# A change to a kernel

A Trainium2 kernel in raw Bass. Each change is traced through the code before it is run; then its result is given, and at the end why.

## The inputs

From the reference program:

~~~python
D_MODEL = 1024
BATCH = 1
SEQ = 512
DEPTH = 1
DEC_BATCH = 1
DEC_SEQ = 2048
PAST_LEN = 128
N_MEM = 256
BRANCH_W = 512
N_BRANCH = 3
EPS = 1e-6
GLA_HEADS = 4
GLA_DK = 64
GLA_DV = 128
GLA_RANK = 16
GLA_TAU = 16.0
GLA_CHUNK = 64
GLA_Q = GLA_HEADS * GLA_DK
GLA_V = GLA_HEADS * GLA_DV
DIFF_HEADS = 4
DIFF_HD = 64
DIFF_DV = 2 * DIFF_HD
DIFF_QK = DIFF_HEADS * 2 * DIFF_HD
DIFF_V = DIFF_HEADS * DIFF_DV
Q_BLOCK = 128
CROSS_HEADS = 4
CROSS_HD = 128
CROSS_Q = CROSS_HEADS * CROSS_HD
SPLITS = (GLA_Q, GLA_Q, GLA_V, 2 * GLA_RANK, BRANCH_W,
          DIFF_QK, DIFF_QK, DIFF_V, BRANCH_W,
          CROSS_Q, BRANCH_W, N_BRANCH * D_MODEL)
IN_COLS = GLA_Q * 2 + GLA_V + 2 * GLA_RANK + BRANCH_W + DIFF_QK * 2 + DIFF_V + BRANCH_W + CROSS_Q + BRANCH_W + N_BRANCH * D_MODEL
kernel_name = "hybrid_gla_diffattn_memxattn_encoder"
_drawn_inputs = setup_inputs
def setup_inputs(seed: int = 0) -> dict:
    key = jax.random.key(seed)
    ks = jax.random.split(key, 17)
    f32 = jnp.float32
    nrm = lambda k, s: jax.random.normal(k, s, f32)
    return {
        "x_prompt": nrm(ks[0], (BATCH, SEQ, D_MODEL)),
        "x_sample": nrm(ks[1], (DEC_BATCH, DEC_SEQ, D_MODEL)),
        "mem_prompt": nrm(ks[2], (BATCH, N_MEM, D_MODEL)),
        "mem_sample": nrm(ks[3], (DEC_BATCH, N_MEM, D_MODEL)),
        "norm_g": 1.0 + 0.02 * nrm(ks[4], (DEPTH, D_MODEL)),
        "w_in": nrm(ks[5], (DEPTH, D_MODEL, IN_COLS)) * D_MODEL ** -0.5,
        "gla_gate_w2": nrm(ks[6], (DEPTH, 2, GLA_RANK, GLA_Q)) * GLA_RANK ** -0.5,
        "gla_gate_b": 0.1 * nrm(ks[7], (DEPTH, 2, GLA_Q)),
        "gla_norm_g": 1.0 + 0.02 * nrm(ks[8], (DEPTH, GLA_DV)),
        "diff_lambda": 0.1 * nrm(ks[9], (DEPTH, 4, DIFF_HD)),
        "diff_norm_g": 1.0 + 0.02 * nrm(ks[10], (DEPTH, DIFF_DV)),
        "mem_norm_g": 1.0 + 0.02 * nrm(ks[11], (DEPTH, D_MODEL)),
        "w_mem_kv": nrm(ks[12], (DEPTH, D_MODEL, 2 * CROSS_Q)) * D_MODEL ** -0.5,
        "w_branch": nrm(ks[13], (DEPTH, N_BRANCH, BRANCH_W, D_MODEL)) * BRANCH_W ** -0.5,
        "w_out": nrm(ks[14], (DEPTH, D_MODEL, D_MODEL)) * D_MODEL ** -0.5,
        "final_norm_g": 1.0 + 0.02 * nrm(ks[15], (D_MODEL,)),
    }
def setup_inputs(seed=0):
    import zlib
    import numpy as np
    out = dict(_drawn_inputs(seed))
    spreads = {}
    factors = {'norm_g': 3.57,
     'gla_gate_b': 4.502,
     'gla_norm_g': 8.0,
     'diff_lambda': 8.0,
     'diff_norm_g': 8.0,
     'mem_norm_g': 8.0,
     'final_norm_g': 2.859}
    for name, (base, spread) in spreads.items():
        noise = np.random.default_rng([zlib.crc32(name.encode()), seed]).standard_normal(out[name].shape)
        drawn = base * np.exp(spread * noise) if base else spread * noise
        out[name] = __import__('jax').numpy.asarray(drawn.astype(out[name].dtype))
    for name, factor in factors.items():
        out[name] = (out[name] * factor).astype(out[name].dtype)
    return out
~~~

## The kernel

This version passes the check below. Parts that the changes do not touch are left out, as marked.

~~~python
import concourse.bass as bass
from concourse import mybir
from contextlib import ExitStack
import numpy as np
FP32 = mybir.dt.float32
FP32R = mybir.dt.float32r
I32 = mybir.dt.int32
ALU = mybir.AluOpType
ACT = mybir.ActivationFunctionType
AXX = mybir.AxisListType.X
P = 128
D = 1024
KT = D // P
SEQS = (512, 2048)
TOK = sum(SEQS)
# ... lines 16 to 18 left out
CH = 512
EPS = 1e-6
LAMBDA_INIT = 0.2
H = 4
# ... lines 23 to 26 left out
W = 512
N_FEAT = 16
GQ_BLOCK, GK_BLOCK, DQ_BLOCK, DK_BLOCK, CQ_BLOCK = 0, 2, 4, 8, 12
SLOPES = [2.0 ** (-8.0 * (h + 1) / H) for h in range(H)]
ALIBI_MID = max(SEQS) - P
ALIBI_W = ALIBI_MID + max(SEQS)
LEVELS = (64, 32, 16, 8, 4, 2, 1)
class Mem:
    def __init__(self, nc, ctx, phase):
        self.nc, self.ctx, self.phase = nc, ctx, phase
        self.allocated = []
    def sb(self, name, shape, dtype=FP32):
        return self.ctx.enter_context(self.nc.sbuf_tensor(f"{self.phase}_{name}", shape, dtype))
    def ps(self, name, shape):
        return self.ctx.enter_context(self.nc.psum_tensor(f"{self.phase}_{name}", shape, FP32))
    def sem(self, name):
        s = self.nc.alloc_semaphore(f"{self.phase}_{name}")
        self.allocated.append(s)
        return s
# ... lines 46 to 51 left out
    def sems(self, name, n):
        return [self.sem(f"{name}{i}") for i in range(n)]
# ... lines 54 to 57 left out
class Chain:
    def __init__(self, engine, semaphore, base=0):
        self.engine, self.semaphore, self.base, self.n = engine, semaphore, base, 0
    def __call__(self, instruction):
        self.n += 1
        instruction.then_inc(self.semaphore, 1)
        self.engine.wait_ge(self.semaphore, self.base + self.n)
# ... lines 65 to 72 left out
def product3(pe, out, a_hi, a_lo, b_hi, b_lo, first, last):
    pe.matmul(out, a_hi, b_hi, start=first, stop=False)
    pe.matmul(out, a_hi, b_lo, start=False, stop=False)
    return pe.matmul(out, a_lo, b_hi, start=False, stop=last)
def phase_norm(nc, x_all, gains, ident_dram, hT_hi, hT_lo):
    with ExitStack() as ctx:
        m = Mem(nc, ctx, "norm")
        B = 2
# ... lines 81 to 84 left out
        ident = m.sb("ident", [P, P])
        stat = m.sb("stat", [P, B, 4])
        hi = m.sb("hi", [P, B, KT, P], FP32R)
        lo = m.sb("lo", [P, B, KT, P], FP32R)
        tp = m.ps("tp", [P, B, 2, 512])
        consts_in = m.sem("consts_in")
# ... lines 91 to 94 left out
        hi_ready = m.sem("hi_ready")
        lo_ready = m.sem("lo_ready")
# ... lines 97 to 160 left out
def phase_project(nc, name, hT_hi, hT_lo, first_token, n_chunks, w_stream, n_stream, w_narrow, w_values, featT, narrowT, values):
    with ExitStack() as ctx:
        m = Mem(nc, ctx, name)
        NV, NN = len(w_values), len(w_narrow)
        SLOTS, BANKS, TT, COLS = 2, 4, CH // P, W // P
# ... lines 166 to 168 left out
        h_hi, h_lo = (m.sb(f"h_{s}", [P, KT, CH], FP32R) for s in ("hi", "lo"))
        raw = m.sb("raw", [P, SLOTS, KT, P])
        w_hi, w_lo = (m.sb(f"w_{s}", [P, SLOTS, KT, P], FP32R) for s in ("hi", "lo"))
        wn_hi, wn_lo = (m.sb(f"wn_{s}", [P, max(NN, 1), KT, P], FP32R) for s in ("hi", "lo"))
        wv_hi, wv_lo = (m.sb(f"wv_{s}", [P, NV, KT, W], FP32R) for s in ("hi", "lo"))
# ... lines 174 to 181 left out
        stored = m.sems("stored", SLOTS)
# ... lines 183 to 191 left out
        out_slot = [(n_resident + s) % SLOTS for s in range(SLOTS)]
# ... lines 193 to 298 left out
        hi, lo = (m.sb(n, [P, B, N2], FP32R) for n in ("hi", "lo"))
# ... lines 300 to 306 left out
        hi_ready = m.sem("hi_ready")
        lo_ready = m.sem("lo_ready")
        stored = m.sems("stored", B)
# ... lines 310 to 364 left out
    for n, half in enumerate(LEVELS):
# ... lines 366 to 372 left out
        for n, half in enumerate(LEVELS):
# ... lines 374 to 376 left out
    half = LEVELS[n]
# ... lines 378 to 380 left out
def phase_gla_forward(nc, featT, L_hi_dram, L_lo_dram, v_dram, sums_dram, picked_dram, diag_dram, ident_dram,
                      o_dram, qb_dram, kb_dram, decb_dram):
    with ExitStack() as ctx:
        m = Mem(nc, ctx, "glaf")
        S, PAIRS, NL = 2, H // 2, len(LEVELS)
        GROUP = 3
        LG = 4
        qk = m.sb("qk", [P, S, 4, P])
        L_hi, L_lo = (m.sb(f"L_{s}", [P, S, 2, PAIRS, P], FP32R) for s in ("hi", "lo"))
# ... lines 390 to 394 left out
        ident = m.sb("ident", [P, P])
# ... lines 396 to 404 left out
        o_ps = m.ps("o_ps", [P, 2, 512])
        td_ps = m.ps("td_ps", [P, 2, PAIRS, P])
        t_ps, d_ps = td_ps[:, 0], td_ps[:, 1]
        consts_in = m.sem("consts_in")
        loads_started = m.sem("loads_started")
        sums_ready = m.sem("sums_ready")
        qk_in, L_in, v_in = (m.sems(n, S) for n in ("qk_in", "L_in", "v_in"))
# ... lines 412 to 417 left out
        turned = m.sem("turned")
        k_ready = m.sem("k_ready")
# ... lines 420 to 423 left out
        cleared = m.sem("cleared")
        stored = m.sems("stored", S)
# ... lines 426 to 585 left out
def phase_gla_backward(nc, v_dram, o_dram, qb_dram, kb_dram, decb_dram, gain_dram, ident_dram, oT):
    with ExitStack() as ctx:
        m = Mem(nc, ctx, "glab")
        S, PAIRS = 2, H // 2
# ... lines 590 to 598 left out
        ident = m.sb("ident", [P, P])
        stat = m.sb("stat", [P, 4, H])
        state = m.sb("state", [P, PAIRS, GV])
        out = m.sb("out", [P, S, H, P])
        o_ps = m.ps("o_ps", [P, S, 2, 512])
        d_ps = m.ps("d_ps", [P, S, 512])
        t_ps = m.ps("t_ps", [P, S, H, P])
        consts_in = m.sem("consts_in")
# ... lines 607 to 610 left out
        cleared = m.sem("cleared")
# ... lines 612 to 614 left out
        turned = m.sem("turned")
        copied = m.sem("copied")
        stored = m.sems("stored", S)
# ... lines 618 to 620 left out
        def groups(engine, body):
            for group, (j0, j1, first) in enumerate(GROUPS):
                with engine.Fori(0, (j1 - j0) // S) as i:
                    for b in range(S):
                        t0 = engine.snap((first + (j1 - j0 - 1 - b) * P) - i * (S * P))
# ... lines 626 to 664 left out
        def _(dve):
# ... lines 666 to 686 left out
            for group, (j0, j1, first) in enumerate(GROUPS):
# ... lines 688 to 690 left out
                dve.memset(state[:, :, :], 0.0).then_inc(cleared, 1)
                dve.wait_ge(cleared, group + 1)
# ... lines 693 to 696 left out
        def _(act):
            act.preload_act_table(ACT.Exp)
            def tile(n, i, b, group, t0):
                act.wait_ge(turned, n + 1)
                act.wait_ge(stored[b], i * 16)
                act.activation(out[:, b].rearrange("p h t -> p (h t)"), t_ps[:, b].rearrange("p h t -> p (h t)"), ACT.Copy).then_inc(copied, 1)
                act.wait_ge(copied, n + 1)
                act.dma_start(oT[0:H, :, bass.ds(t0, P)].rearrange("h p t -> p h t"), out[:, b]).then_inc(stored[b], 16)
            groups(act, tile)
            for b in range(S):
                act.wait_ge(stored[b], TOK // P // S * 16)
# ... lines 708 to 752 stand in the diff
        turned = m.sem("turned")
# ... lines 754 to 905 stand in the diff
            step(dve.tensor_reduce(lam[:, 0:2], lam_products[:, :, :], AXX, ALU.add))
# ... lines 907 to 950 stand in the diff
        S, HD = 2, P
        MT = N_MEM // P
        SCALE = HD ** -0.5
        kT = m.sb("kT", [P, 2, H, N_MEM])
        v = m.sb("v", [P, 2, MT, H * HD])
        q = m.sb("q", [P, S, H, P])
        p = m.sb("p", [P, S, H, N_MEM])
        pT = m.sb("pT", [P, S, MT, H, P])
        o = m.sb("o", [P, S, H, HD])
        ident = m.sb("ident", [P, P])
        stat = m.sb("stat", [P, S, 4, H])
        MAX, NEG_MAX, SUM, RSUM = range(4)
        s_ps = m.ps("s_ps", [P, H, N_MEM])
        t_ps = m.ps("t_ps", [P, 2, 2, 512])
        o_ps = m.ps("o_ps", [P, S, H, HD])
        consts_in = m.sem("consts_in")
        q_in = m.sems("q_in", S)
        scores_done = m.sem("scores_done")
        stat_steps = m.sem("stat_steps")
        max_ready = m.sem("max_ready")
        p_ready = m.sem("p_ready")
        sums_inverted = m.sem("sums_inverted")
        turned = m.sem("turned")
        pT_ready = m.sem("pT_ready")
        pv_done = m.sem("pv_done")
        scaled = m.sem("scaled")
        stored = m.sems("stored", S)
# ... lines 978 to 1018 left out
        def _(act):
            act.preload_act_table(ACT.Exp)
            def tile(n, i, b, g):
                act.wait_ge(max_ready, n + 1)
                act.wait_ge(turned, i * (2 * S))
                for h in range(H):
                    done = act.activation(p[:, b, h], s_ps[:, h], ACT.Exp, bias=stat[:, b, NEG_MAX, h:h + 1], scale=SCALE,
                                          accum_out=stat[:, b, SUM, h:h + 1])
# ... lines 1027 to 1033 left out
                act.wait_ge(scaled, n + 1)
                act.dma_start(o_dram[bass.ds(n * P, P), :], o[:, b].rearrange("p h v -> p (h v)")).then_inc(stored[b], 16)
            tiles(act, tile)
            for b in range(S):
                act.wait_ge(stored[b], TOK // P // S * 16)
        @block.vector
        def _(dve):
            def tile(n, i, b, g):
                dve.wait_ge(scores_done, n + 1)
                dve.wait_ge(scaled, i * S)
                dve.tensor_reduce(stat[:, b, MAX], s_ps[:, :, :], AXX, ALU.max).then_inc(stat_steps, 1)
                dve.wait_ge(stat_steps, n + 1)
                dve.tensor_scalar(stat[:, b, NEG_MAX], stat[:, b, MAX], -SCALE, None, ALU.mult).then_inc(max_ready, 1)
                dve.wait_ge(p_ready, n + 1)
                dve.reciprocal(stat[:, b, RSUM], stat[:, b, SUM]).then_inc(sums_inverted, 1)
                dve.wait_ge(pv_done, i * S)
                for k in range(MT):
# ... lines 1051 to 1060 stand in the diff
        ident = m.sb("ident", [P, P])
        stat = m.sb("stat", [P, 4, H])
        out = m.sb("out", [P, S, NO, H * P])
        t_ps = m.ps("t_ps", [P, S, NO, H * P])
        consts_in = m.sem("consts_in")
        o_in = m.sems("o_in", S)
        steps = m.sem("steps")
        normed = m.sem("normed")
        turned = m.sem("turned")
        copied = m.sem("copied")
        stored = m.sems("stored", S)
        block = m.block()
        n_i = TOK // P // S
        STEPS = 3 + RSQRT_STEPS
        @block.sync
# ... lines 1076 to 1086 stand in the diff
            dve.tensor_scalar(gain[:, :], gain[:, :], 1.0 - LAMBDA_INIT, None, ALU.mult).then_inc(steps, 1)
            with dve.Fori(0, n_i) as i:
                for b in range(S):
                    dve.wait_ge(o_in[b], i * (16 * NO) + 16 * NO)
                    dve.wait_ge(normed, i * S + b)
                    step = Chain(dve, steps, (i * S + b) * STEPS + 1)
                    step(dve.tensor_tensor(sq[:, :, :], o[:, b, 0], o[:, b, 0], ALU.mult))
                    step(dve.tensor_reduce(stat[:, 0], sq[:, :, :], AXX, ALU.add))
                    step(dve.tensor_scalar(stat[:, 1], stat[:, 0], 1.0 / P, EPS, ALU.mult, ALU.add))
                    rsqrt(step, dve, stat[:, 2], stat[:, 1], stat[:, 3])
                    for h in range(H):
                        done = dve.scalar_tensor_tensor(o[:, b, 0, h], o[:, b, 0, h], stat[:, 2, h:h + 1], gain[:, :], ALU.mult, ALU.mult)
                    done.then_inc(normed, 1)
        @block.tensor
        def _(pe):
            pe.wait_ge(consts_in, 32)
# ... lines 1103 to 1126 left out
def phase_merge(nc, x_all, hT_hi, hT_lo, oT, w_z, w_gb, w_o, final_gain, ident_dram, y):
    with ExitStack() as ctx:
        m = Mem(nc, ctx, "merge")
        S, NZ, NG, NO, NB, WT = 2, 12, 24, KT, 3, W // P
        UNITS, COMB, TT, NC = NZ + NG + NO, NZ + NG, CH // P, TOK // CH
        RAW = KT + WT
        h_hi, h_lo = (m.sb(f"h_{s}", [P, KT, CH], FP32R) for s in ("hi", "lo"))
        raw = m.sb("raw", [P, S, RAW, P])
        w_hi, w_lo = (m.sb(f"w_{s}", [P, S, RAW, P], FP32R) for s in ("hi", "lo"))
        o = m.sb("o", [P, S, CH])
        br_hi, br_lo = (m.sb(f"br_{s}", [P, NZ, CH], FP32R) for s in ("hi", "lo"))
        me_hi, me_lo = (m.sb(f"me_{s}", [P, KT, CH], FP32R) for s in ("hi", "lo"))
# ... lines 1139 to 1141 left out
        outT = m.sb("outT", [P, NO, CH])
# ... lines 1143 to 1145 left out
        ident = m.sb("ident", [P, P])
        stat = m.sb("stat", [P, 4, TT])
# ... lines 1148 to 1150 left out
        consts_in = m.sem("consts_in")
        h_in = m.sems("h_in", KT)
        raw_in = m.sems("raw_in", S)
        o_in = m.sems("o_in", S)
# ... lines 1155 to 1160 left out
        combined = m.sem("combined")
        steps = m.sem("steps")
        out_copied = m.sem("out_copied")
        turned = m.sem("turned")
# ... lines 1165 to 1220 left out
        def split_hi(act, c, n, s, kt, free=True):
# ... lines 1222 to 1272 left out
            def low(c, n, s, kt):
                pool.wait_ge(hi_split, c * UNITS + n + 1)
                pool.tensor_tensor(w_lo[:, s, 0:kt], raw[:, s, 0:kt], w_hi[:, s, 0:kt], ALU.subtract).then_inc(lo_split, 1)
# ... lines 1276 to 1331 left out
        def _(dve):
            dve.wait_ge(consts_in, 32)
            with dve.Fori(0, NC) as c:
# ... lines 1335 to 1345 left out
                with dve.Fori(0, NG // (S * NB)) as i:
                    for j in range(S * NB):
# ... lines 1348 to 1361 left out
                        hi = me_hi[:, bass.ds(i * S + d, 1)].rearrange("p a t -> p (a t)")
                        lo = me_lo[:, bass.ds(i * S + d, 1)].rearrange("p a t -> p (a t)")
                        step(dve.tensor_copy(hi, total[:, :]))
                        dve.tensor_tensor(lo, total[:, :], hi, ALU.subtract).then_inc(combined, 1)
                for t in range(TT):
                    dve.wait_ge(turned, c * TT + (t + 1))
                    dve.wait_ge(x_in[t], c * 16 + 16)
                    dve.tensor_tensor(x[:, t], tp[:, t % S], x[:, t], ALU.add).then_inc(added, 1)
                step = Chain(dve, steps, c * STEPS + (NZ * Z_STEPS + NO * G_STEPS))
                dve.wait_ge(squared, c * TT + TT)
                step(dve.tensor_scalar(stat[:, 1], stat[:, 0], 1.0 / D, EPS, ALU.mult, ALU.add))
                rsqrt(step, dve, stat[:, 2], stat[:, 1], stat[:, 3])
                for t in range(TT):
                    dve.scalar_tensor_tensor(x[:, t], x[:, t], stat[:, 2, t:t + 1], gain[:, :], ALU.mult, ALU.mult).then_inc(normed, 1)
def build(nc, x_all, gains, w_stream, w_glr, w_values, w_mem, w_mem_values, w2, gla_sums, gla_picked, gla_diag,
          gla_gain, alibi, slopes, lambdas, diff_gain, w_z, w_gb, w_o, final_gain, ident, y):
    def scratch(name, *shape):
        return nc.dram_tensor(f"scratch_{name}", shape, FP32, kind="Internal").ap()
    hT_hi, hT_lo = scratch("hT_hi", KT, P, ROWS), scratch("hT_lo", KT, P, ROWS)
    featT, glrT = scratch("featT", N_FEAT, P, TOK), scratch("glrT", P, TOK)
# ... lines 1382 to 1388 stand in the diff
    phase_project(nc, "proj", hT_hi, hT_lo, 0, TOK // CH, w_stream, N_FEAT, [w_glr], [w_values[0], w_values[1]],
                  featT, [glrT], [gla_v, diff_v])
    phase_project(nc, "mem", hT_hi, hT_lo, TOK, 1, w_mem, H, [], [w_mem_values], memkT, [], [mem_v])
    phase_decay(nc, glrT, w2, L_hi, L_lo)
# ... lines 1393 to 1401 stand in the diff
    np.cumsum([0, H * GK, H * GK, W, 2 * RANK, W, W, W, W, W, W, W]).tolist()))
def column_block(w, start, width=P):
    return np.ascontiguousarray(w[:, start:start + width].reshape(-1, P, width).transpose(1, 0, 2))
def blocks(w, start, n):
    return [column_block(w, start + P * j) for j in range(n)]
def on_partitions(a):
    return np.ascontiguousarray(np.broadcast_to(a, (P, *a.shape)))
def layout(x_prompt, x_sample, mem_prompt, mem_sample, norm_g, w_in, gla_gate_w2, gla_gate_b, gla_norm_g,
           diff_lambda, diff_norm_g, mem_norm_g, w_mem_kv, w_branch, w_out, final_norm_g):
    w, at = w_in[0], OFFSETS
# ... lines 1412 to 1417 left out
    slopes = np.array([[64 ** -0.5 / s, s, -s] for s in SLOPES], np.float32)
# ... lines 1419 to 1454 left out
~~~

## The check

Each version is built for the chip and then run in the instruction-level simulator with its race detector on. The run must end, and the outputs must be finite and agree with the reference within bounds. A version can fail by a data race, a semaphore race, a deadlock, NaN or inf, wrong values, a read of memory that it has not written, or a refusal by the build. The simulator fills memory that was never written with NaN and refuses most reads of bytes that still belong to an earlier tile. The race detector takes semaphore waits and drains, with what follows from them, as order. Queue order serves between TensorE's matmuls and transposes, except in the row-tile case below; on another engine it does not order a compute instruction's write after an earlier compute instruction's read, whatever the distance. It also counts as data races, when nothing orders them, two engines on one PSUM bank and 32-partition quadrant, reads included; two matmuls from different row tiles of one tiling mode into one bank and quadrant; and two Pool instructions in which different Q7 cores both read or both write the same 16 partitions, the cores being counted from each operand's start partition. A wait on an engine's compute instruction covers its earlier compute instructions. Most reads of SBUF or PSUM bytes last written under another tensor's name are refused, padding included.

## Change 1, to the kernel above

~~~diff
--- before.py
+++ after.py
@@ -708,45 +708,50 @@
 def phase_diff(nc, name, featT, v_dram, first, T, alibi_dram, slopes_dram, lambda_dram, ident_dram, o_dram):
     with ExitStack() as ctx:
         m = Mem(nc, ctx, name)
-        S, HD, TG = 2, 64, 4
+        S, HD, G, LAG = 2, 64, 4, 5
         nq, half = T // P, min(T, 1024)
-        halves, turns = T // half, T // (TG * P)
+        halves, KU = T // half, T // P // G
         SH = 2 * halves
+        HB = 2 * G // nq if nq < 2 * G else 1
+        U, BODIES = HB * nq, H // HB
         k_raw = m.sb("k_raw", [P, 2, T])
-        k_hi, k_lo = (m.sb(f"k_{s}", [P, S, 2, T], FP32R) for s in ("hi", "lo"))
+        k_hi, k_lo = (m.sb(f"k_{s}", [P, 2, T], FP32R) for s in ("hi", "lo"))
         v_raw = m.sb("v_raw", [P, nq, P])
-        v_hi, v_lo = (m.sb(f"v_{s}", [P, S, nq, P], FP32R) for s in ("hi", "lo"))
+        v_hi, v_lo = (m.sb(f"v_{s}", [P, nq, P], FP32R) for s in ("hi", "lo"))
         q_raw = m.sb("q_raw", [P, S, 2, P])
         q = m.sb("q", [P, S, 2, P], FP32R)
         table = m.sb("table", [P, 2 * T - P])
-        bias = m.sb("bias", [P, S, T])
         p = m.sb("p", [P, S, 2, T])
-        aT_hi, aT_lo = (m.sb(f"aT_{s}", [P, 2, TG, P], FP32R) for s in ("hi", "lo"))
-        o = m.sb("o", [P, S, P])
+        a = m.sb("a", [P, 2, G, T])
+        aT_hi, aT_lo = (m.sb(f"aT_{s}", [P, 2, G * P], FP32R) for s in ("hi", "lo"))
+        outT = m.sb("outT", [P, G * P])
+        o = m.sb("o", [P, 2, G, P])
         slopes = m.sb("slopes", [P, H, 3])
         lam_in = m.sb("lam_in", [P, 2, 2, HD])
         lam_products = m.sb("lam_products", [P, 2, HD])
         lam = m.sb("lam", [P, 6])
         ident = m.sb("ident", [P, P])
         stat = m.sb("stat", [P, S, 10])
-        MAX, NEG_MAX, SUM, RSUM, RATIO = 0, 2, 4, 6, 8
+        MAX, NEG_MAX, SUM, RATIO = 0, 4, 6, 8
+        inverse = m.sb("inverse", [P, 2, G, 2])
+        inverse_out = m.sb("inverse_out", [P, G])
         s_ps = m.ps("s_ps", [P, 2, 1024])
-        t_ps = m.ps("t_ps", [P, 2, TG * P])
-        o_ps = m.ps("o_ps", [P, S, 512])
+        t_ps = m.ps("t_ps", [P, 2, G * P])
+        oT_ps = m.ps("oT_ps", [P, G * P])
+        o_ps = m.ps("o_ps", [P, G, P])
         consts_in = m.sem("consts_in")
-        kv_in = m.sem("kv_in")
-        kv_free = m.sem("kv_free")
-        kv_hi = m.sem("kv_hi")
-        kv_ready = m.sem("kv_ready")
+        cleared = m.sem("cleared")
+        k_in, k_hi_ready, k_ready = (m.sem(f"k_{s}") for s in ("in", "hi_ready", "ready"))
+        v_in, v_hi_ready, v_ready = (m.sem(f"v_{s}") for s in ("in", "hi_ready", "ready"))
         q_in = m.sems("q_in", S)
-        bias_in = m.sems("bias_in", S)
         q_hi_ready = m.sem("q_hi_ready")
         q_ready = m.sem("q_ready")
         scores_done = m.sem("scores_done")
         biased = m.sem("biased")
         max_ready = m.sem("max_ready")
         p_ready = m.sem("p_ready")
-        ratio_steps = m.sem("ratio_steps")
+        inverted = m.sem("inverted")
+        ratio_ready = m.sem("ratio_ready")
         lam_steps = m.sem("lam_steps")
         lam_exp = m.sem("lam_exp")
         combined = m.sem("combined")
@@ -754,152 +759,227 @@
         hi_ready = m.sem("hi_ready")
         lo_ready = m.sem("lo_ready")
         turn_used = m.sem("turn_used")
+        outT_ready = m.sem("outT_ready")
+        inverse_taken = m.sem("inverse_taken")
+        turned_back = m.sem("turned_back")
         scaled = m.sem("scaled")
-        stored = m.sems("stored", S)
-        sp_passed, act_passed, dve_passed = (m.sem(f"{e}_passed") for e in ("sp", "act", "dve"))
-        Q0, SCORES0, BIASED0, TURNED0, LO0, USED0, SCALED0 = S, SH, SH, turns, 2, 2, S
+        stored = m.sems("stored", 2)
+        sp_passed, act_passed, dve_passed, pool_passed = (m.sem(f"{e}_passed") for e in ("sp", "act", "dve", "pool"))
+        SCORES0, BIASED0, Q0, TURNED0, LO0, USED0, COMBINED0 = SH, 2, 1, 3 * KU, 1, 1, 2
+        split_units = [u for u in range(U) if (u - LAG) % nq == 0]
         block = m.block()
         class Unit:
-            def __init__(self, h, i, j):
-                self.h, self.b = h, j % S
-                self.tile = i * S + j
-                self.n = h * nq + i * S + j
-                self.m = h * (nq // S) + i + j // S
-        def pipeline(engine, stage1, stage2, unroll_heads=False):
-            def head(h, last):
-                with engine.Fori(0, (nq - S) // S) as i:
-                    for j in range(S):
-                        stage1(Unit(h, i, j + 1))
-                        stage2(Unit(h, i, j))
-                stage1(Unit(h, nq // S - 1, 1))
-                stage2(Unit(h, nq // S - 1, 0))
-                if not last:
-                    stage1(Unit(h + 1, 0, 0))
-                stage2(Unit(h, nq // S - 1, 1))
-            stage1(Unit(0, 0, 0))
-            if unroll_heads:
-                for h in range(H - 1):
-                    head(h, False)
-            else:
-                with engine.Fori(0, H - 1) as h:
-                    head(h, False)
-            head(H - 1, True)
-        def tslot(b, t):
-            return (b * turns + t) % 2
+            def __init__(self, c, u):
+                self.u, self.n, self.h, self.tile = u, c * U + u, c * HB + u // nq, u % nq
+                self.slot, self.turn = u % S, c * (U // S) + u // S
+                self.old, self.old_group = (u - 2) % G, (u - 2) // G % 2
+                self.quarter, self.group = (u - LAG) % G, (u - LAG) // G % 2
+                self.group_combined = c * U + G * ((u - LAG) // G) + G + 2 + COMBINED0
+                self.out = c * (U // G) + (u - 1) // G
+                self.out_slot, self.out_turn = (u - 1) // G % 2, c * (U // G // 2) + (u - 1) // G // 2
+                self.starts_out, self.ends_out = u % G == 1, u % G == 0
+                self.splits_v = (u - LAG) % nq == 0
+                self.v_splits = c * HB + 1 + sum(s <= u for s in split_units)
+                self.v_head = c * HB + (u - LAG) // nq
+                self.s = self.n * KU
+                self.e = self.n * SH
+        def turns(engine, body):
+            with engine.Fori(0, BODIES) as c:
+                for u in range(U):
+                    body(Unit(c, u), True)
+            for u in range(LAG):
+                body(Unit(BODIES, u), False)
+        def slot(u, c):
+            return (u.u * KU + c) % 2
         def one(ap, i):
             return ap[:, bass.ds(i, 1), :].rearrange("p o c -> p (o c)")
+        def keys(b):
+            return b // halves, slice(b % halves * half, (b % halves + 1) * half)
         @block.sync
         def _(sp):
             for dst, src in ((table[:, :], alibi_dram[:, ALIBI_MID - (T - P):ALIBI_MID + T]), (slopes[:, :, :], slopes_dram),
                              (lam_in[:, :, :, :], lambda_dram), (ident[:, :], ident_dram)):
                 sp.dma_start(dst, src).then_inc(consts_in, 16)
-            sp.wait_ge(consts_in, 64)
-            with sp.Fori(0, H) as h:
+            def load_v(h):
+                if h:
+                    sp.wait_ge(v_ready, h + (1 if nq > LAG else 2))
+                sp.dma_start(v_raw[:, :, :], v_dram[first:first + T, h * P:(h + 1) * P].rearrange("(n p) v -> p n v", p=P)).then_inc(v_in, 16)
+            for h in range(H):
+                if h:
+                    sp.wait_ge(k_ready, h * SH)
+                src = featT[DK_BLOCK + h, :, first:first + T].rearrange("(i d) t -> d i t", i=2)
+                for r in (slice(0, HD), slice(HD, P)):
+                    sp.dma_start(k_raw[r], src).then_inc(k_in, 16)
+                if h == 0 or nq > LAG:
+                    load_v(h)
                 with sp.Fori(0, nq // S) as i:
                     for b in range(S):
-                        u = Unit(h, i, b)
-                        start = sp.snap((T - P - b * P) - i * (S * P))
-                        sp.wait_ge(q_ready, u.n + Q0 - S + 1)
-                        sp.wait_ge(biased, u.n * SH)
+                        sp.wait_ge(q_ready, i * S + (h * nq + b - S + 1 + Q0))
                         sp.sem_inc(sp_passed, 1)
-                        src = featT[bass.ds(h + DQ_BLOCK, 1), :, bass.ds(u.tile * P + first, P)].rearrange("o (i d) t -> d (o i) t", i=2)
+                        src = featT[DQ_BLOCK + h, :, bass.ds(i * (S * P) + (b * P + first), P)].rearrange("(i d) t -> d i t", i=2)
                         for r in (slice(0, HD), slice(HD, P)):
                             sp.dma_start(q_raw[r, b], src).then_inc(q_in[b], 16)
-                        sp.dma_start(bias[:, b], table[:, bass.ds(start, T)]).then_inc(bias_in[b], 16)
+                if h and nq <= LAG:
+                    load_v(h)
         @block.gpsimd
         def _(pool):
-            for h in range(H):
-                s = h % S
-                src = featT[DK_BLOCK + h, :, first:first + T].rearrange("(i d) t -> d i t", i=2)
-                if h:
-                    pool.wait_ge(kv_ready, 2 * h)
-                for r in (slice(0, HD), slice(HD, P)):
-                    pool.dma_start(k_raw[r], src).then_inc(kv_in, 16)
-                pool.dma_start(v_raw[:, :, :], v_dram[first:first + T, h * P:(h + 1) * P].rearrange("(n p) v -> p n v", p=P)).then_inc(kv_in, 16)
-                pool.wait_ge(kv_in, 48 * (h + 1))
-                if h >= S:
-                    pool.wait_ge(turn_used, USED0 + (h - 1) * nq * turns)
-                pool.tensor_copy(k_hi[:, s], k_raw[:, :, :]).then_inc(kv_hi, 1)
-                pool.wait_ge(kv_hi, 2 * h + 1)
-                pool.tensor_tensor(k_lo[:, s], k_raw[:, :, :], k_hi[:, s], ALU.subtract).then_inc(kv_ready, 1)
-                pool.tensor_copy(v_hi[:, s], v_raw[:, :, :]).then_inc(kv_hi, 1)
-                pool.wait_ge(kv_hi, 2 * h + 2)
-                pool.tensor_tensor(v_lo[:, s], v_raw[:, :, :], v_hi[:, s], ALU.subtract).then_inc(kv_ready, 1)
+            pool.sem_inc(q_ready, Q0)
+            pool.sem_inc(combined, COMBINED0)
+            pool.memset(a[:, 1], 0.0).then_inc(cleared, 1)
+            pool.wait_ge(consts_in, 64)
+            pool.wait_ge(cleared, 3)
+            low = slice(HD, P)
+            def turn(u, scores):
+                if scores:
+                    pool.wait_ge(q_in[u.slot], u.turn * 32 + 32)
+                    pool.wait_ge(scores_done, u.e + (SCORES0 - SH))
+                    pool.sem_inc(pool_passed, 1)
+                    scale = one(slopes, u.h)
+                    pool.tensor_scalar(q[:, u.slot], q_raw[:, u.slot], scale[:, 0:1], None, ALU.mult).then_inc(q_hi_ready, 1)
+                    pool.wait_ge(q_hi_ready, u.n + 1)
+                    pool.sem_inc(pool_passed, 1)
+                    pool.scalar_tensor_tensor(q[low, u.slot], q_raw[low, u.slot], one(slopes[low], u.h)[:, 0:1], q[low, u.slot],
+                                              ALU.mult, ALU.subtract).then_inc(q_ready, 1)
+                elif u.u >= 2:
+                    return
+                pool.wait_ge(ratio_ready, u.n)
+                pool.wait_ge(turned, (u.n - u.u) * KU + KU * (G * ((u.u - 2) // G) + 1) + TURNED0)
+                pool.sem_inc(pool_passed, 1)
+                pool.scalar_tensor_tensor(a[:, u.old_group, u.old], p[:, u.slot, 1], stat[:, u.slot, RATIO:RATIO + 1], p[:, u.slot, 0],
+                                          ALU.mult, ALU.add).then_inc(combined, 1)
+            turns(pool, turn)
         @block.tensor
         def _(pe):
             pe.sem_inc(scores_done, SCORES0)
             pe.sem_inc(turned, TURNED0)
             pe.sem_inc(turn_used, USED0)
             pe.wait_ge(consts_in, 64)
-            def scores(u):
-                pe.wait_ge(kv_ready, u.h * 2 + 2)
-                pe.wait_ge(q_ready, u.n + (Q0 + 1))
-                for i in range(2):
-                    for f in range(halves):
-                        n = i * halves + f
-                        pe.wait_ge(biased, u.n * SH + (BIASED0 + n - 1))
-                        for c in range(half // 512):
-                            keys = slice(f * half + c * 512, f * half + (c + 1) * 512)
-                            for k, part in enumerate((k_hi, k_lo)):
-                                done = pe.matmul(s_ps[:, n % 2, c * 512:(c + 1) * 512], q[:, u.b, i],
-                                                 part[:, u.h % S, i, keys], start=k == 0, stop=k == 1)
-                        done.then_inc(scores_done, 1)
-            def values(u):
-                pe.wait_ge(combined, u.n + 1)
-                pe.wait_ge(scaled, u.n + (SCALED0 - S + 1))
-                for t in range(turns + 1):
-                    if t < turns:
-                        s = tslot(u.b, t)
-                        pe.wait_ge(lo_ready, u.n * turns + (LO0 + t - 1))
-                        for k in range(TG):
-                            cols = slice((t * TG + k) * P, (t * TG + k + 1) * P)
-                            done = pe.transpose(t_ps[:, s, k * P:(k + 1) * P], p[:, u.b, 0, cols], ident[:, :])
-                        done.then_inc(turned, 1)
-                    if t > 0:
-                        s = tslot(u.b, t - 1)
-                        pe.wait_ge(lo_ready, u.n * turns + (LO0 + t))
-                        for k in range(TG):
-                            kt = (t - 1) * TG + k
-                            done = product3(pe, o_ps[:, u.b, 0:P], aT_hi[:, s, k], aT_lo[:, s, k], v_hi[:, u.h % S, kt], v_lo[:, u.h % S, kt],
-                                            kt == 0, kt == nq - 1)
-                        done.then_inc(turn_used, 1)
-            pipeline(pe, scores, values, unroll_heads=True)
+            pe.wait_ge(cleared, 3)
+            pe.matmul(oT_ps[:, :], ident[:, :], a[:, 0, 0, 0:G * P], start=True, stop=True)
+            def scores(u, b):
+                i, cols = keys(b)
+                if b == 0:
+                    pe.wait_ge(q_ready, u.n + (1 + Q0))
+                if u.tile == 0:
+                    pe.wait_ge(k_ready, u.h * SH + (b + 1))
+                pe.wait_ge(biased, u.e + (b - 1 + BIASED0))
+                for c in range(half // 512):
+                    for n, part in enumerate((k_hi, k_lo)):
+                        done = pe.matmul(s_ps[:, b % 2, c * 512:(c + 1) * 512], q[:, u.slot, i],
+                                         part[:, i, cols.start + c * 512:cols.start + (c + 1) * 512], start=n == 0, stop=n == 1)
+                done.then_inc(scores_done, 1)
+            def transposes(u, c):
+                if c == 0:
+                    pe.wait_ge(combined, u.group_combined)
+                pe.wait_ge(lo_ready, u.s + (c - 1 + LO0))
+                kt = u.quarter * KU + c
+                for j in range(G):
+                    done = pe.transpose(t_ps[:, slot(u, c), j * P:(j + 1) * P], a[:, u.group, j, kt * P:(kt + 1) * P], ident[:, :])
+                done.then_inc(turned, 1)
+            def values(u, c):
+                if c == 0:
+                    pe.wait_ge(v_ready, u.v_splits)
+                    if u.starts_out:
+                        pe.wait_ge(outT_ready, u.out + 1)
+                pe.wait_ge(lo_ready, u.s + (c + 1 + LO0))
+                kt, s = u.quarter * KU + c, slot(u, c)
+                product3(pe, oT_ps[:, :], v_hi[:, kt], v_lo[:, kt], aT_hi[:, s], aT_lo[:, s], kt == 0, kt == nq - 1).then_inc(turn_used, 1)
+            def turn_back(u):
+                pe.wait_ge(outT_ready, u.out + 1)
+                pe.wait_ge(scaled, u.out)
+                for j in range(G):
+                    done = pe.transpose(o_ps[:, j], outT[:, j * P:(j + 1) * P], ident[:, :])
+                done.then_inc(turned_back, 1)
+            def turn(u, has_scores):
+                def score(b):
+                    if has_scores and b < SH:
+                        scores(u, b)
+                score(0)
+                transposes(u, 0)
+                if KU > 1:
+                    transposes(u, 1)
+                score(1)
+                if u.starts_out:
+                    turn_back(u)
+                for c in range(KU):
+                    values(u, c)
+                    if c + 2 < KU:
+                        transposes(u, c + 2)
+                        score(c + 2)
+            turns(pe, turn)
+            turn_back(Unit(BODIES, LAG))
         @block.scalar
         def _(act):
             act.preload_act_table(ACT.Exp)
-            act.sem_inc(scaled, SCALED0)
             act.wait_ge(lam_steps, 2)
             act.activation(lam[:, 2:4], lam[:, 0:2], ACT.Exp).then_inc(lam_exp, 1)
-            def softmax(u):
-                act.wait_ge(q_in[u.b], u.m * 32 + 32)
-                act.wait_ge(scores_done, u.n * SH)
+            act.wait_ge(v_in, 16)
+            act.activation(v_hi[:, :, :], v_raw[:, :, :], ACT.Copy).then_inc(v_hi_ready, 1)
+            act.wait_ge(cleared, 3)
+            def high(u, c):
+                act.wait_ge(turned, u.s + (c + 1 + TURNED0))
+                act.wait_ge(turn_used, u.s + (c - 1 + USED0))
+                act.activation(aT_hi[:, slot(u, c)], t_ps[:, slot(u, c)], ACT.Copy).then_inc(hi_ready, 1)
+            def exponentials(u, i):
+                act.wait_ge(max_ready, u.n * 2 + (i + 1))
                 act.sem_inc(act_passed, 1)
-                act.activation(q[:, u.b].rearrange("p i t -> p (i t)"), q_raw[:, u.b].rearrange("p i t -> p (i t)"), ACT.Identity,
-                               scale=one(slopes, u.h)[:, 0:1]).then_inc(q_hi_ready, 1)
-                for i in range(2):
-                    act.wait_ge(max_ready, u.n * 2 + (i + 1))
-                    act.sem_inc(act_passed, 1)
-                    act.activation(p[:, u.b, i], p[:, u.b, i], ACT.Exp, bias=stat[:, u.b, NEG_MAX + i:NEG_MAX + i + 1],
-                                   scale=one(slopes, u.h)[:, 1:2], accum_out=stat[:, u.b, SUM + i:SUM + i + 1]).then_inc(p_ready, 1)
-            def values(u):
-                for t in range(turns):
-                    s = tslot(u.b, t)
-                    act.wait_ge(turned, u.n * turns + (TURNED0 + t + 1))
-                    act.wait_ge(turn_used, u.n * turns + (USED0 + t - 1))
-                    act.activation(aT_hi[:, s].rearrange("p k c -> p (k c)"), t_ps[:, s], ACT.Copy).then_inc(hi_ready, 1)
-                act.wait_ge(turn_used, u.n * turns + (USED0 + turns))
-                act.wait_ge(stored[u.b], u.m * 16)
-                act.activation(o[:, u.b], o_ps[:, u.b, 0:P], ACT.Identity, scale=stat[:, u.b, RSUM:RSUM + 1]).then_inc(scaled, 1)
-                act.wait_ge(scaled, u.n + (SCALED0 + 1))
-                act.dma_start(o_dram[bass.ds(u.tile * P + first, P), bass.ds(u.h * P, P)], o[:, u.b]).then_inc(stored[u.b], 16)
-            pipeline(act, softmax, values)
-            for b in range(S):
-                act.wait_ge(stored[b], H * nq // S * 16)
+                act.activation(p[:, u.slot, i], p[:, u.slot, i], ACT.Exp, bias=stat[:, u.slot, NEG_MAX + i:NEG_MAX + i + 1],
+                               scale=one(slopes, u.h)[:, 1:2], accum_out=stat[:, u.slot, SUM + i:SUM + i + 1]).then_inc(p_ready, 1)
+            def take_output(u):
+                act.wait_ge(turn_used, u.s + USED0)
+                act.wait_ge(turned_back, u.out)
+                act.activation(outT[:, :], oT_ps[:, :], ACT.Copy).then_inc(outT_ready, 1)
+                act.wait_ge(scaled, u.out)
+                act.wait_ge(inverted, u.n)
+                act.activation(inverse_out[:, :], inverse[:, u.out_slot, :, 0], ACT.Copy).then_inc(inverse_taken, 1)
+            def scale_output(u):
+                act.wait_ge(turned_back, u.out + 1)
+                act.wait_ge(inverse_taken, u.out + 1)
+                act.wait_ge(stored[u.out_slot], u.out_turn * 16)
+                for j in range(G):
+                    done = act.activation(o[:, u.out_slot, j], o_ps[:, j], ACT.Identity, scale=inverse_out[:, j:j + 1])
+                done.then_inc(scaled, 1)
+                act.wait_ge(scaled, u.out + 1)
+                act.dma_start(o_dram[bass.ds(u.out * (G * P), G * P), :].rearrange("(j p) v -> p j v", p=P), o[:, u.out_slot]).then_inc(stored[u.out_slot], 16)
+            def turn(u, has_scores):
+                if has_scores and u.tile == 0:
+                    act.wait_ge(k_in, u.h * 32 + 32)
+                    act.wait_ge(scores_done, u.e + SCORES0)
+                    for b in range(SH):
+                        i, cols = keys(b)
+                        act.activation(k_hi[:, i, cols], k_raw[:, i, cols], ACT.Copy).then_inc(k_hi_ready, 1)
+                if u.splits_v:
+                    act.wait_ge(v_in, u.v_head * 16 + 16)
+                    act.wait_ge(turn_used, u.s + USED0)
+                    act.activation(v_hi[:, :, :], v_raw[:, :, :], ACT.Copy).then_inc(v_hi_ready, 1)
+                if u.starts_out:
+                    take_output(u)
+                for c in range(min(KU, 2)):
+                    high(u, c)
+                if has_scores:
+                    exponentials(u, 0)
+                for c in range(2, KU):
+                    high(u, c)
+                if u.starts_out:
+                    scale_output(u)
+                if has_scores:
+                    exponentials(u, 1)
+            turns(act, turn)
+            last = Unit(BODIES, LAG)
+            take_output(last)
+            scale_output(last)
+            n_out = BODIES * (U // G) + 2
+            for b in range(2):
+                act.wait_ge(stored[b], n_out // 2 * 16)
         @block.vector
         def _(dve):
-            dve.sem_inc(q_ready, Q0)
             dve.sem_inc(biased, BIASED0)
             dve.sem_inc(lo_ready, LO0)
+            dve.memset(a[:, 0], 0.0).then_inc(cleared, 1)
+            dve.memset(p[:, :, :, :], 0.0)
+            dve.memset(inverse[:, :, :, :], 1.0)
+            dve.memset(stat[:, :, :], 1.0).then_inc(cleared, 1)
+            dve.wait_ge(cleared, 3)
             dve.wait_ge(consts_in, 64)
             step = Chain(dve, lam_steps)
             step(dve.tensor_tensor(lam_products[:, :, :], lam_in[:, :, 0], lam_in[:, :, 1], ALU.mult))
@@ -907,44 +987,56 @@
             dve.wait_ge(lam_exp, 1)
             step(dve.tensor_tensor(lam[:, 4:5], lam[:, 3:4], lam[:, 2:3], ALU.subtract))
             step(dve.tensor_scalar(lam[:, 5:6], lam[:, 4:5], 1.0, -LAMBDA_INIT, ALU.mult, ALU.add))
-            def softmax(u):
-                dve.wait_ge(q_hi_ready, u.n + 1)
-                low = slice(HD, P)
-                dve.scalar_tensor_tensor(q[low, u.b].rearrange("p i t -> p (i t)"), q_raw[low, u.b].rearrange("p i t -> p (i t)"),
-                                         one(slopes[low], u.h)[:, 0:1], q[low, u.b].rearrange("p i t -> p (i t)"),
-                                         ALU.mult, ALU.subtract).then_inc(q_ready, 1)
-                dve.wait_ge(bias_in[u.b], u.m * 16 + 16)
-                dve.wait_ge(turned, u.n * turns)
-                for i in range(2):
-                    for f in range(halves):
-                        n = i * halves + f
-                        keys = slice(f * half, (f + 1) * half)
-                        if f:
-                            dve.wait_ge(biased, u.n * SH + (BIASED0 + n))
-                        dve.wait_ge(scores_done, u.n * SH + (SCORES0 + n + 1))
-                        dve.sem_inc(dve_passed, 1)
-                        dve.tensor_tensor_reduce(out=p[:, u.b, i, keys], in0=s_ps[:, n % 2, 0:half], in1=bias[:, u.b, keys], scale=1.0,
-                                                 scalar=stat[:, u.b, MAX + f - 1:MAX + f] if f else -3.0e38, op0=ALU.add, op1=ALU.max,
-                                                 accum_out=stat[:, u.b, MAX + f:MAX + f + 1]).then_inc(biased, 1)
-                    dve.wait_ge(biased, u.n * SH + (BIASED0 + (i + 1) * halves))
-                    dve.tensor_scalar(stat[:, u.b, NEG_MAX + i:NEG_MAX + i + 1], stat[:, u.b, MAX + halves - 1:MAX + halves],
+            dve.wait_ge(v_hi_ready, 1)
+            dve.tensor_tensor(v_lo[:, :, :], v_raw[:, :, :], v_hi[:, :, :], ALU.subtract).then_inc(v_ready, 1)
+            def bias_max(u, b):
+                i, cols = keys(b)
+                f, start = b % halves, T - P - u.tile * P
+                if b == 0:
+                    dve.wait_ge(combined, u.n + (1 + COMBINED0))
+                if f:
+                    dve.wait_ge(biased, u.e + (b + BIASED0))
+                dve.wait_ge(scores_done, u.e + (b + 1 + SCORES0))
+                dve.sem_inc(dve_passed, 1)
+                at = MAX + 2 * i + f
+                dve.tensor_tensor_reduce(out=p[:, u.slot, i, cols], in0=s_ps[:, b % 2, 0:half], in1=table[:, start + cols.start:start + cols.stop],
+                                         scale=1.0, scalar=stat[:, u.slot, at - 1:at] if f else -3.0e38, op0=ALU.add, op1=ALU.max,
+                                         accum_out=stat[:, u.slot, at:at + 1]).then_inc(biased, 1)
+                if f == halves - 1:
+                    dve.wait_ge(biased, u.e + (b + 1 + BIASED0))
+                    dve.tensor_scalar(stat[:, u.slot, NEG_MAX + i:NEG_MAX + i + 1], stat[:, u.slot, at:at + 1],
                                       one(slopes, u.h)[:, 2:3], None, ALU.mult).then_inc(max_ready, 1)
-                    if i == 0:
-                        dve.wait_ge(max_ready, u.n * 2 + 1)
-            def values(u):
-                dve.wait_ge(p_ready, u.n * 2 + 2)
-                dve.wait_ge(scaled, u.n + (SCALED0 - S + 1))
-                step = Chain(dve, ratio_steps, u.n * 2)
-                step(dve.reciprocal(stat[:, u.b, RSUM:RSUM + 2], stat[:, u.b, SUM:SUM + 2]))
-                step(dve.tensor_scalar(stat[:, u.b, RATIO:RATIO + 1], stat[:, u.b, RSUM + 1:RSUM + 2], stat[:, u.b, SUM:SUM + 1],
-                                       lam[:, 5:6], ALU.mult, ALU.mult))
-                dve.scalar_tensor_tensor(p[:, u.b, 0], p[:, u.b, 1], stat[:, u.b, RATIO:RATIO + 1], p[:, u.b, 0], ALU.mult, ALU.add).then_inc(combined, 1)
-                for t in range(turns):
-                    s = tslot(u.b, t)
-                    dve.wait_ge(hi_ready, u.n * turns + (t + 1))
-                    dve.tensor_tensor(aT_lo[:, s].rearrange("p k c -> p (k c)"), t_ps[:, s], aT_hi[:, s].rearrange("p k c -> p (k c)"),
-                                      ALU.subtract).then_inc(lo_ready, 1)
-            pipeline(dve, softmax, values)
+            def low(u, c):
+                dve.wait_ge(hi_ready, u.s + (c + 1))
+                dve.tensor_tensor(aT_lo[:, slot(u, c)], t_ps[:, slot(u, c)], aT_hi[:, slot(u, c)], ALU.subtract).then_inc(lo_ready, 1)
+            def ratio(u):
+                if not isinstance(u.n, int) or u.u < 1:
+                    b, j, g = (u.u - 1) % S, (u.u - 1) % G, (u.u - 1) // G % 2
+                    dve.wait_ge(p_ready, u.n * 2)
+                    dve.wait_ge(combined, u.n + COMBINED0)
+                    if u.starts_out:
+                        dve.wait_ge(inverse_taken, u.out + 1)
+                    dve.reciprocal(inverse[:, g, j], stat[:, b, SUM:SUM + 2]).then_inc(inverted, 1)
+                    dve.wait_ge(inverted, u.n + 1)
+                    dve.tensor_scalar(stat[:, b, RATIO:RATIO + 1], inverse[:, g, j, 1:2], stat[:, b, SUM:SUM + 1],
+                                      lam[:, 5:6], ALU.mult, ALU.mult).then_inc(ratio_ready, 1)
+            def turn(u, has_scores):
+                if has_scores and u.tile == 0:
+                    for b in range(SH):
+                        i, cols = keys(b)
+                        dve.wait_ge(k_hi_ready, u.h * SH + (b + 1))
+                        dve.tensor_tensor(k_lo[:, i, cols], k_raw[:, i, cols], k_hi[:, i, cols], ALU.subtract).then_inc(k_ready, 1)
+                if u.splits_v:
+                    dve.wait_ge(v_hi_ready, u.v_splits)
+                    dve.tensor_tensor(v_lo[:, :, :], v_raw[:, :, :], v_hi[:, :, :], ALU.subtract).then_inc(v_ready, 1)
+                for b in range(SH):
+                    if has_scores:
+                        bias_max(u, b)
+                    if b < KU:
+                        low(u, b)
+                    if b == 1:
+                        ratio(u)
+            turns(dve, turn)
 def phase_cross(nc, featT, kT_dram, v_dram, ident_dram, o_dram):
     with ExitStack() as ctx:
         m = Mem(nc, ctx, "cross")
@@ -1051,10 +1143,10 @@
                     dve.wait_ge(turned, n * 2 + (k + 1))
                     dve.tensor_copy(pT[:, b, k].rearrange("p h t -> p (h t)"), t_ps[:, b, k]).then_inc(pT_ready, 1)
             tiles(dve, tile)
-def phase_heads(nc, o_drams, gains_dram, ident_dram, oT):
+def phase_heads(nc, diff_o, cross_o, gains_dram, ident_dram, oT):
     with ExitStack() as ctx:
         m = Mem(nc, ctx, "heads")
-        S, NO = 2, len(o_drams)
+        S, NO = 2, 2
         o = m.sb("o", [P, S, NO, H, P])
         sq = m.sb("sq", [P, H, P])
         gain = m.sb("gain", [P, P])
@@ -1076,11 +1168,13 @@
         def _(sp):
             sp.dma_start(gain[:, :], gains_dram).then_inc(consts_in, 16)
             sp.dma_start(ident[:, :], ident_dram).then_inc(consts_in, 16)
-            with sp.Fori(0, n_i) as i:
-                for b in range(S):
-                    sp.wait_ge(turned, i * S)
-                    for k, src in enumerate(o_drams):
-                        sp.dma_start(o[:, b, k].rearrange("p h v -> p (h v)"), src[bass.ds(i * (S * P) + b * P, P), :]).then_inc(o_in[b], 16)
+            for g, (t0, t1) in enumerate(((0, SEQS[0]), (SEQS[0], TOK))):
+                heads = diff_o[g][2 * CH:, :].rearrange("(h t) v -> t h v", h=H)
+                with sp.Fori(0, (t1 - t0) // P // S) as i:
+                    for b in range(S):
+                        sp.wait_ge(turned, i * S + t0 // P)
+                        sp.dma_start(o[:, b, 0], heads[bass.ds(i * (S * P) + b * P, P)]).then_inc(o_in[b], 16)
+                        sp.dma_start(o[:, b, 1].rearrange("p h v -> p (h v)"), cross_o[bass.ds(i * (S * P) + (b * P + t0), P), :]).then_inc(o_in[b], 16)
         @block.vector
         def _(dve):
             dve.wait_ge(consts_in, 32)
@@ -1382,7 +1476,8 @@
     memkT, mem_v = scratch("memkT", H, P, MEM), scratch("mem_v", MEM, W)
     gla_v, diff_v = scratch("gla_v", TOK, W), scratch("diff_v", TOK, W)
     L_hi, L_lo = scratch("L_hi", TOK, W), scratch("L_lo", TOK, W)
-    gla_o, diff_o, cross_o = scratch("gla_o", TOK, W), scratch("diff_o", TOK, W), scratch("cross_o", TOK, W)
+    gla_o, cross_o = scratch("gla_o", TOK, W), scratch("cross_o", TOK, W)
+    diff_o = [scratch(f"diff_o{g}", 2 * CH + H * T, P) for g, T in enumerate(SEQS)]
     qb, kb, decb = scratch("qb", TOK, H * GK), scratch("kb", TOK, H * GK), scratch("decb", TOK, H // 2)
     oT = scratch("oT", 3 * H, P, TOK)
     phase_norm(nc, x_all, gains, ident, hT_hi, hT_lo)
@@ -1393,9 +1488,9 @@
     phase_gla_forward(nc, featT, L_hi, L_lo, gla_v, gla_sums, gla_picked, gla_diag, ident, gla_o, qb, kb, decb)
     phase_gla_backward(nc, gla_v, gla_o, qb, kb, decb, gla_gain, ident, oT)
     for g, T in enumerate(SEQS):
-        phase_diff(nc, f"diff{g}", featT, diff_v, sum(SEQS[:g]), T, alibi, slopes, lambdas, ident, diff_o)
+        phase_diff(nc, f"diff{g}", featT, diff_v, sum(SEQS[:g]), T, alibi, slopes, lambdas, ident, diff_o[g])
     phase_cross(nc, featT, memkT, mem_v, ident, cross_o)
-    phase_heads(nc, [diff_o, cross_o], diff_gain, ident, oT)
+    phase_heads(nc, diff_o, cross_o, diff_gain, ident, oT)
     phase_merge(nc, x_all, hT_hi, hT_lo, oT, w_z, w_gb, w_o, final_gain, ident, y)
 OFFSETS = dict(zip(
     ("g_q", "g_k", "g_v", "g_lr", "z_a", "d_q", "d_k", "d_v", "z_b", "c_q", "z_c", "gate"),
~~~

### Trace

1. Hunks in order.
- `phase_diff` tensors: `k_hi/k_lo` and `v_hi/v_lo` lose their double slot. `bias` goes. `a` [P,2,G,T], `outT`, `inverse`, `inverse_out` and `oT_ps` are new; `o` and `o_ps` are reshaped; `stat` indices move.
- Semaphores: the kv ones become k_* and v_*. `cleared`, `inverted`, `ratio_ready`, `outT_ready`, `inverse_taken`, `turned_back` and `pool_passed` are new.
- `Unit`/`turns` replace `pipeline`: a Fori over BODIES with U units each, then LAG=5 draining units.
- SP loads k, v and q. Pool makes q and the combined `a`. PE does scores, transposes, transposed values and turn-back. ACT does highs, exps and output. DVE does bias/max, lows and ratios.
- `phase_heads` and `build`: `diff_o` becomes two DRAM scratches with 2*CH leading rows.

2. Constants. T=512: nq=4, KU=1, SH=2, HB=2, U=8, BODIES=2, so N=16 units. T=2048: nq=16, KU=4, SH=4, U=16, BODIES=4, N=64.

3. Does SBUF fit at T=2048? In bytes: k 49152, v 24576, q_raw and q 4096, table 15872, p 32768, a 65536, aT 8192, outT 2048, o 4096, lam_in 1024, lam_products 512, ident 512, slopes 48, lam 24, stat 80, inverse 64, inverse_out 16. The sum is 208616. The SBUF page of the Trainium skill leaves about 208 KiB, so about 4,200 bytes remain. PSUM is 4+2+1+1 = 8 banks. Both fit.

4. q path. SP's load for unit n waits `q_ready` at n-1+Q0 = n, which means unit n-2 was consumed. Pool's overwrite of `q[slot]` waits `scores_done` at n*SH, which is scores through n-2 on top of SCORES0=SH. Unit 2 at T=512 waits 4 = 2+2. Closed.

5. Score banks and p. PE waits `biased` at index m+1 with BIASED0=2, so m-2 has been drained before its slot is rewritten. DVE writes `p[slot]` after `combined` reaches n+3, which includes Pool's read of tile n-2 at unit n. Pool n needs `ratio_ready` n, from DVE unit n-1, so no cycle arises there.

6. The `a` buffer. Pool at unit n writes tile n-2 into group g=(n-2)//4 and waits `turned` at KU*(4g+1)+3KU, which is transposes through unit 4g, the last reader of group g-2. At n=0 the threshold is 0 and it writes zeros into `a[:,1,2]`, made by its own memset after `cleared` 3. PE unit 5 waits `combined` 8 = 2+6, which includes tile 3, combined at unit 5. Drain unit N+1 waits N+4, and Pool's two drain turns bring `combined` to N+4. Those counts agree.

7. Transposed ring. For index k, PE's rewrite of `t_ps` waits `lo_ready` k, so low k-2 is done. ACT's rewrite of `aT_hi` waits `turn_used` k, so value k-2 is done. Values wait `lo_ready` k+2, so low k is done. ACT and DVE touch one `t_ps` bank in the order of `hi_ready`. No bank conflict follows.

8. v splits at T=512: one initial, then n=1 and 5 (head 0 again), 9 (head 1), 13 (head 2), 17 (head 3). The drain includes u=1, giving a total of 6. `v_splits` at drain u=1 is 4+1+1 = 6. SP loads head 1 at `v_ready` 3, after n=5. At T=2048 the splits are at u=5 of each body: 5 in all, and the drain asks 5. ACT rewrites `v_hi` only after `turn_used` covers earlier units, whose values had waited `v_ready`, so DVE's earlier read is ordered too. k is the same through `scores_done`, `k_hi_ready` and `k_ready`.

9. Output counters. `take_output` at u%4==1 waits turned-back and scaled counts of `out`, and `turn_back` waits `outT_ready` at out+1. First trip: `out`=0 moves zeros to rows 0..511. Group g lands at out g+2, which `phase_heads` meets with `[2*CH:, :]`. Stores number 6 and 18, half per slot, matching `n_out`.

10. Inverse counters: is `act.wait_ge(inverted, u.n)` always reachable? The only increment is `dve.reciprocal(inverse[:, g, j], ...).then_inc(inverted, 1)` inside `ratio`, guarded by `if not isinstance(u.n, int) or u.u < 1`. In the Fori, `c` is symbolic, so units 0..N-1 each add one. In the drain `Unit(BODIES, u)` has an int n, so only u=0 adds one and u=1..4 are skipped. The final value is N+1.
First trip: n=1 asks 1, given by DVE unit 0. Middle, T=512: n=9 asks 9, given by unit 8. Drain u=1: n=17 asks 17 = N+1, met by drain unit 0.

11. After the drain ACT runs `last = Unit(BODIES, LAG)` and `take_output(last)`. Here n = 2*8+5 = 21. Its first wait, `turn_used` at 21+1 = 22, is met, since PE ran units 0..20 with USED0=1. `turned_back` asks out = 5; PE did 4 in the loop and 1 in the drain, so it is met. `scaled` asks 5 and is met likewise. Then `inverted` must reach 21, while DVE has finished its whole stream at 17. No other instruction increments it. ACT is stuck, and PE's closing `turn_back` has only the already issued `outT_ready` and the already met `scaled` to wait for, so it cannot help. `inverse_taken` and `scale_output(last)` never happen. At T=2048 the same wait would ask 69 against 65.

12. Could the guard be read otherwise? `self.n = c * U + u` with c=BODIES is plain Python arithmetic, so `isinstance` is true. The last group's inverses were in fact complete at count 17; only the threshold is too high.

13. Pool operands. The low-half `scalar_tensor_tensor` begins at partition 64 and is followed by the full-width combine and by the next unit's `tensor_scalar`, which reads `slopes` from partition 0. Under the check's counting of cores from the operand start, different cores read partitions 64..127 in neighbouring Pool instructions. The only explicit wait on an own Pool result there is `q_hi_ready`, before the low op; nothing on Pool waits for that unit's `q_ready` after it. Whether read against read is reported here depends on how the detector applies that rule to these bytes, so this stays a possible earlier data race. The full-width write of `q` before the low write is ordered by the `q_hi_ready` wait.

14. `phase_heads`: each `o_in[b]` still gets 32 per pair. The wait `turned >= i*S + t0//P` starts at 4 in the second sequence, which keeps the count continuous. Nothing fails there, and the run would not reach it.

15. Weighing. The unreachable `inverted` wait in the first `phase_diff` call holds on every schedule. The Pool core overlap could be reported sooner but is less certain. The forecast is that the run stops in `diff0` with ACT waiting for `inverted` 21 while it stands at 17.

Verdict before the run: it deadlocks (chance of passing: 3 in 100).

### Result

The version was refused by the build.

~~~text
ValueError: I-4318: Engine Pool is invalid for TensorScalarPtr instruction. Must be DVE. A scalar_tensor_tensor runs only on the Vector engine (DVE), and the compiler refuses the program. Use nc.vector.scalar_tensor_tensor
  line 824, in phase_diff: @block.gpsimd
  line 850, in _: turns(pool, turn)
  line 789, in turns: body(Unit(c, u), True)
  line 841, in turn: pool.scalar_tensor_tensor(q[low, u.slot], q_raw[low, u.slot], one(slopes[low], u.h)[:, 0:1], q[low, u.slot],
~~~

## Why change 1 failed

Another version passed the same check. Against the failing version (the hunks that bear on the fault; 3 others are left out):

~~~diff
--- before.py
+++ after.py
@@ -720,6 +720,7 @@
         v_hi, v_lo = (m.sb(f"v_{s}", [P, nq, P], FP32R) for s in ("hi", "lo"))
         q_raw = m.sb("q_raw", [P, S, 2, P])
         q = m.sb("q", [P, S, 2, P], FP32R)
+        q_scale = m.sb("q_scale", [P, 1])
         table = m.sb("table", [P, 2 * T - P])
         p = m.sb("p", [P, S, 2, T])
         a = m.sb("a", [P, 2, G, T])
@@ -744,7 +745,8 @@
         k_in, k_hi_ready, k_ready = (m.sem(f"k_{s}") for s in ("in", "hi_ready", "ready"))
         v_in, v_hi_ready, v_ready = (m.sem(f"v_{s}") for s in ("in", "hi_ready", "ready"))
         q_in = m.sems("q_in", S)
-        q_hi_ready = m.sem("q_hi_ready")
+        q_scale_ready = m.sem("q_scale_ready")
+        q_steps = m.sem("q_steps")
         q_ready = m.sem("q_ready")
         scores_done = m.sem("scores_done")
         biased = m.sem("biased")
@@ -754,6 +756,7 @@
         ratio_ready = m.sem("ratio_ready")
         lam_steps = m.sem("lam_steps")
         lam_exp = m.sem("lam_exp")
+        p_scaled = m.sem("p_scaled")
         combined = m.sem("combined")
         turned = m.sem("turned")
         hi_ready = m.sem("hi_ready")
@@ -833,20 +836,26 @@
                 if scores:
                     pool.wait_ge(q_in[u.slot], u.turn * 32 + 32)
                     pool.wait_ge(scores_done, u.e + (SCORES0 - SH))
+                    if u.tile == 0:
+                        pool.wait_ge(q_scale_ready, u.h + 1)
+                    pool.wait_ge(combined, u.n + COMBINED0)
                     pool.sem_inc(pool_passed, 1)
-                    scale = one(slopes, u.h)
-                    pool.tensor_scalar(q[:, u.slot], q_raw[:, u.slot], scale[:, 0:1], None, ALU.mult).then_inc(q_hi_ready, 1)
-                    pool.wait_ge(q_hi_ready, u.n + 1)
+                    pool.tensor_scalar(q_raw[:, u.slot], q_raw[:, u.slot], q_scale[:, 0:1], None, ALU.mult).then_inc(q_steps, 1)
+                    pool.wait_ge(q_steps, u.n * 2 + 1)
                     pool.sem_inc(pool_passed, 1)
-                    pool.scalar_tensor_tensor(q[low, u.slot], q_raw[low, u.slot], one(slopes[low], u.h)[:, 0:1], q[low, u.slot],
-                                              ALU.mult, ALU.subtract).then_inc(q_ready, 1)
+                    pool.tensor_copy(q[:, u.slot], q_raw[:, u.slot]).then_inc(q_steps, 1)
+                    pool.wait_ge(q_steps, u.n * 2 + 2)
+                    pool.sem_inc(pool_passed, 1)
+                    pool.tensor_tensor(q[low, u.slot], q_raw[low, u.slot], q[low, u.slot], ALU.subtract).then_inc(q_ready, 1)
+                    pool.wait_ge(q_ready, u.n + (1 + Q0))
                 elif u.u >= 2:
                     return
-                pool.wait_ge(ratio_ready, u.n)
+                else:
+                    pool.wait_ge(combined, u.n + COMBINED0)
+                pool.wait_ge(p_scaled, u.n)
                 pool.wait_ge(turned, (u.n - u.u) * KU + KU * (G * ((u.u - 2) // G) + 1) + TURNED0)
                 pool.sem_inc(pool_passed, 1)
-                pool.scalar_tensor_tensor(a[:, u.old_group, u.old], p[:, u.slot, 1], stat[:, u.slot, RATIO:RATIO + 1], p[:, u.slot, 0],
-                                          ALU.mult, ALU.add).then_inc(combined, 1)
+                pool.tensor_tensor(a[:, u.old_group, u.old], p[:, u.slot, 1], p[:, u.slot, 0], ALU.add).then_inc(combined, 1)
             turns(pool, turn)
         @block.tensor
         def _(pe):
@@ -925,12 +934,15 @@
                 act.sem_inc(act_passed, 1)
                 act.activation(p[:, u.slot, i], p[:, u.slot, i], ACT.Exp, bias=stat[:, u.slot, NEG_MAX + i:NEG_MAX + i + 1],
                                scale=one(slopes, u.h)[:, 1:2], accum_out=stat[:, u.slot, SUM + i:SUM + i + 1]).then_inc(p_ready, 1)
+            def scale_probs(u):
+                b = (u.u - 1) % S
+                act.wait_ge(ratio_ready, u.n + 1)
+                act.activation(p[:, b, 1], p[:, b, 1], ACT.Identity, scale=stat[:, b, RATIO:RATIO + 1]).then_inc(p_scaled, 1)
             def take_output(u):
                 act.wait_ge(turn_used, u.s + USED0)
                 act.wait_ge(turned_back, u.out)
                 act.activation(outT[:, :], oT_ps[:, :], ACT.Copy).then_inc(outT_ready, 1)
                 act.wait_ge(scaled, u.out)
-                act.wait_ge(inverted, u.n)
                 act.activation(inverse_out[:, :], inverse[:, u.out_slot, :, 0], ACT.Copy).then_inc(inverse_taken, 1)
             def scale_output(u):
                 act.wait_ge(turned_back, u.out + 1)
@@ -945,6 +957,8 @@
                 if has_scores and u.tile == 0:
                     act.wait_ge(k_in, u.h * 32 + 32)
                     act.wait_ge(scores_done, u.e + SCORES0)
+                    act.sem_inc(act_passed, 1)
+                    act.activation(q_scale[:, :], one(slopes, u.h)[:, 0:1], ACT.Copy).then_inc(q_scale_ready, 1)
                     for b in range(SH):
                         i, cols = keys(b)
                         act.activation(k_hi[:, i, cols], k_raw[:, i, cols], ACT.Copy).then_inc(k_hi_ready, 1)
@@ -958,6 +972,8 @@
                     high(u, c)
                 if has_scores:
                     exponentials(u, 0)
+                if has_scores or u.u == 0:
+                    scale_probs(u)
                 for c in range(2, KU):
                     high(u, c)
                 if u.starts_out:
~~~

The change moves two fused operations from the Vector engine to Pool. The removed lines had `dve.scalar_tensor_tensor(q[low, u.b]...` and `dve.scalar_tensor_tensor(p[:, u.b, 0], ...`. The new ones are `pool.scalar_tensor_tensor(q[low, u.slot], ...` and `pool.scalar_tensor_tensor(a[:, u.old_group, u.old], ...`.

The deciding rule comes from the message: a `scalar_tensor_tensor` is a TensorScalarPtr instruction that runs only on DVE. The builder checks as it traces. `turns(pool, turn)` calls the body for unit 0, the first Pool `scalar_tensor_tensor` there is the `q[low, u.slot]` one, and the ValueError names it. The second call would likely be refused alike (not run).

The repair is a cure, since neither instruction remains. Pool now scales `q_raw` in place by `q_scale`, copies it to `q`, and subtracts with `pool.tensor_tensor(q[low, u.slot], q_raw[low, u.slot], q[low, u.slot], ALU.subtract)`. For `a`, `scale_probs` multiplies `p[:, b, 1]` by the ratio on the Scalar engine, and Pool only adds under `p_scaled`. `q_scale_ready`, `q_steps` and `p_scaled` order the pieces.

On a chip. The build refuses this version, so no program exists and nothing reaches a chip.

The trace in hindsight. Step 13 went wrong. It opens "Pool operands" and takes up the low-half `scalar_tensor_tensor` only for its partitions and Q7 cores, assuming that Pool has the instruction. The removed lines show both operations on `dve`, and every `scalar_tensor_tensor` kept in the printed code is on `dve`, so the move needed an engine check. The GPSIMD page names `memset`, `tensor_copy` and `tensor_tensor`, never this one; it does not forbid it either.

The hang of steps 10 to 12 recounts correctly: `inverted` ends at 17 while `take_output(last)` asks 21, and 65 against 69 for the longer sequence. It is not run, as the build stops earlier, so step 15's forecast that the run stops in `diff0`, and the verdict of a deadlock, are false: the version is refused before any run. The passing version lacks it, because `act.wait_ge(inverted, u.n)` is gone and `scale_probs` waits on `ratio_ready` instead. The core overlap of step 13 is not run either; the passing version adds `pool.wait_ge(q_ready, u.n + (1 + Q0))` and waits on `combined`, and reads `q_scale` at full width only.

To carry over. When a change moves an instruction from the Vector engine to Pool, check that Pool accepts that instruction before tracing any semaphore: here a `scalar_tensor_tensor` is refused, while `tensor_scalar`, `tensor_copy` and `tensor_tensor` on Pool stand in the passing version.
